# A change to a kernel

A Trainium2 kernel in raw Bass. Each change is traced through the code before it is run; then its result is given, and at the end why.

## The inputs

From the reference program:

~~~python
D_MODEL = 1024
BATCH = 1
SEQ = 512
DEPTH = 1
HEAD_DIM = 64
PLE_DIM = 256
RMS_EPS = 1e-6
DIL_HEADS = 8
DIL_PATTERNS = ((128, 1), (512, 4), (2048, 16))
DIL_BLOCK = 128
NSA_HEADS = 8
NSA_KV_HEADS = 2
CMP_BLOCK = 32
CMP_STRIDE = 16
CMP_HIDDEN = 256
SLC_BLOCK = 64
SLC_TOP_N = 16
SLC_FORCE = 1e9
WIN_SIZE = 512
WIN_BLOCK = 128
NSA_Q_CHUNK = 64
N_EXPERTS = 64
TOP_K = 8
N_GROUPS = 8
TOP_GROUPS = 4
EXPERT_HIDDEN = 256
SHARED_HIDDEN = 256
ROUTED_SCALE = 2.5
MOE_BLOCK = 256
A_WIDTH = DIL_HEADS * HEAD_DIM
B_WIDTH = NSA_HEADS * HEAD_DIM
KV_WIDTH = NSA_KV_HEADS * HEAD_DIM
IN_SIZES = (A_WIDTH, A_WIDTH, A_WIDTH, B_WIDTH, KV_WIDTH, KV_WIDTH, KV_WIDTH, KV_WIDTH, KV_WIDTH, KV_WIDTH, 3 * NSA_HEADS, D_MODEL, D_MODEL)
IN_COLS = sum(IN_SIZES)
kernel_name = "hybrid_dilated_nsa_moe_block"
~~~

The reference program's inputs, by name, type and shape:

~~~text
x: float32 [1, 512, 1024]
p: float32 [1, 1, 512, 256]
g_mix: float32 [1, 1024]
w_in: float32 [1, 1024, 4888]
cmp_pos_k: float32 [1, 32, 64]
cmp_w1_k: float32 [1, 2048, 256]
cmp_b1_k: float32 [1, 256]
cmp_w2_k: float32 [1, 256, 64]
cmp_pos_v: float32 [1, 32, 64]
cmp_w1_v: float32 [1, 2048, 256]
cmp_b1_v: float32 [1, 256]
cmp_w2_v: float32 [1, 256, 64]
w_branch_a: float32 [1, 512, 1024]
w_branch_b: float32 [1, 512, 1024]
w_out: float32 [1, 1024, 1024]
g_ffn: float32 [1, 1024]
w_router: float32 [1, 1024, 64]
router_bias: float32 [1, 64]
w_gate: float32 [1, 64, 1024, 256]
w_up: float32 [1, 64, 1024, 256]
w_down: float32 [1, 64, 256, 1024]
ws_gate: float32 [1, 1024, 256]
ws_up: float32 [1, 1024, 256]
ws_down: float32 [1, 256, 1024]
g_ple: float32 [1, 1024]
w_ple_gate: float32 [1, 1024, 1024]
w_ple: float32 [1, 256, 1024]
g_final: float32 [1024]
~~~

## The kernel

This version passes the check below. Parts that the changes do not touch are left out, as marked.

~~~python
from contextlib import ExitStack
import numpy as np
import concourse.bass as bass
from concourse import mybir
F32 = mybir.dt.float32
F32R = mybir.dt.float32r
I32 = mybir.dt.int32
BF16 = mybir.dt.bfloat16
ALU = mybir.AluOpType
ACT = mybir.ActivationFunctionType
AX_X = mybir.AxisListType.X
P = 128
S = 512
D = 1024
NT = S // P
# ... lines 16 to 56 left out
def layouts(inputs):
# ... lines 58 to 60 left out
    for name, c in PIECES:
        cols = list(range(c, c + DH)) + list(range(c + 4 * DH, c + 5 * DH)) if name in TWO_PARTS else slice(c, c + P)
# ... lines 63 to 121 left out
def build(nc, a, dbg=None):
# ... lines 123 to 128 left out
    with ctx:
# ... lines 130 to 176 left out
        PIECE = {n: i for i, (n, _) in enumerate(pieces)}
# ... lines 178 to 182 left out
        for n, b_ in enumerate(buf_of):
# ... lines 184 to 186 left out
        for n, (name, _) in enumerate(pieces):
# ... lines 188 to 196 left out
        for n, (name, _) in enumerate(pieces):
# ... lines 198 to 258 left out
        last_unit = {p_: max(i for i, u in enumerate(units) if u["pair"] == p_) for p_ in range(8)}
        first_unit = {p_: min(i for i, u in enumerate(units) if u["pair"] == p_) for p_ in range(8)}
# ... lines 261 to 274 left out
        for f, v in enumerate(products):
# ... lines 276 to 280 left out
        for f, v in enumerate(products):
# ... lines 282 to 369 left out
        def front_tensor(pe):
            def part(f, j):
# ... lines 372 to 375 left out
                if v[0] == "wide":
# ... lines 377 to 379 left out
                    for k in range(2 * j, 2 * j + 2):
                        for i, (zx, zw) in enumerate(PASSES):
                            last = nc.tensor.matmul(out[:, :], w6_hl[:, slot_at[n], zw, k, :], x_hl[:, zx, k, :],
                                                    start=k + i == 0, stop=k == KD - 1 and i == 2)
                elif v[0] == "rows":
# ... lines 385 to 388 left out
                    for k in range(4 * (j % 2), 4 * (j % 2) + 4):
                        for i, (zx, zw) in enumerate(PASSES):
                            last = nc.tensor.matmul(out[:, (t % 2) * 256:(t % 2) * 256 + 256], x_hl[:, zx, k, t * P:(t + 1) * P],
                                                    w6_hl[:, slot_at[n]:slot_at[n] + 2, zw, k, :], start=k + i == 0, stop=k == KD - 1 and i == 2)
                else:
                    if j == 0:
                        pe.wait_ge(s_hg, 2)
                    for k in range(2 * j, 2 * j + 2):
                        for i, (zx, zw) in enumerate(PASSES):
# ... lines 398 to 737 left out
            if len(dims) == 3:
                return v.rearrange("p (a b c) -> p a b c", a=dims[0], b=dims[1])
            return v
        full = lambda r: [(r, 0, 128, 0)]
        trio = lambda a_, b_, c_: [[(v, row, 32, row) for row in (0, 32, 64)] + [(c_, 96, 32, 32 * i)] for i, v in enumerate((a_, b_))]
        pair_of = lambda a_, b_: [(a_, 0, 64, 0), (b_, 64, 64, 0)]
        UNITS = "TPPPPTTTTTTTTTTPTTPTTFTT"
        members = [r for r in range(NFULL + 2 * NTRIO) if r != BIGGEST]
        steps, n_full, n_trio, next_small = [], 0, 0, NFULL + 2 * NTRIO
        for u in UNITS:
            if u == "F":
                steps.append(full(BIGGEST + n_full))
                n_full += 1
            elif u == "P":
                steps.append(pair_of(next_small, next_small + 1))
                next_small += 2
            else:
                steps += trio(members[2 * n_trio], members[2 * n_trio + 1], next_small)
                n_trio += 1
                next_small += 1
        assert (n_full, n_trio, next_small) == (NFULL, NTRIO, NE)
        NS = len(steps)
        LEAD = 8
        GROUPS = [list(range(g, min(g + 4, NS))) for g in range(0, NS, 4)]
        first_step, last_step = {}, {}
        for s, u in enumerate(steps):
            for r, _, _, _ in u:
                first_step.setdefault(r, s)
                last_step[r] = s
        load_order = list(range(NPRE)) + sorted((r for r in first_step if r >= NPRE), key=lambda r: (first_step[r], steps[first_step[r]].index([v for v in steps[first_step[r]] if v[0] == r][0])))
        BUFFER = [1, 2, 3, 5, 0, 4]
        IN_HALVES = (4, 5)
        HALF_STEPS = 4
        slot_of, landed_at, landed_gu, before, holder = {}, {}, {}, {}, {}
        for x, r in enumerate(load_order):
            v = x if x < NSLOT else min(holder, key=lambda i: (last_step[holder[i]], i))
            if v in holder:
                before[r] = holder[v]
            landed_at[r] = 16 + (landed_at[before[r]] if r in before else 0)
            landed_gu[r] = (32 if x in IN_HALVES or r in before and last_step[before[r]] < HALF_STEPS else 16) + (landed_gu[before[r]] if r in before else 0)
            slot_of[r], holder[v] = BUFFER[v], r
        loads = sorted([(last_step[before[r]], 0, x, "gate_up") for x, r in enumerate(load_order) if r in before]
                       + [(last_step[before[r]] + 1, 1, x, "down") for x, r in enumerate(load_order) if r in before])
        posm = wk(NE * NT, NE, NT)
        LIST = 6
        tokw = wk(NE * NT * LIST // 2).bitcast(BF16).rearrange("p (c t e) -> p c t e", c=LIST, t=NT)
        wts = wk(NS)
        idx = wk(NS).bitcast(I32)
        dst = wk(NS).bitcast(I32)
        etab = wk(NOV).bitcast(I32)
        ntot = wk(1).bitcast(I32)
        q128 = wk(NOV)
        order = wk(NE).bitcast(I32)
        onehot = wk(NT * CAP // 2).bitcast(BF16).rearrange("p (a b) -> p a b", a=NT)
        listed, place4 = wk(4 * LIST, 4, LIST), wk(4)
        sg, hid = wk(EH), wk(EH)
        hT = wk(2 * CAP, 2, CAP)
        at_moe = at[0]
        assert at_moe <= WORK - 3072, at_moe
        onehot_too = work[:, at_moe + NT * NE:at_moe + NT * NE + NT * CAP // 2].bitcast(BF16).rearrange("p (a b) -> p a b", a=NT)
        sco, sel, selm, rep, wn, pos1 = (wk(NT * NE, NT, NE) for _ in range(6))
        wk16 = lambda n: wk(n // 2).bitcast(BF16)
        mask, smask = (wk16(NT * NE).rearrange("p (a b) -> p a b", a=NT) for _ in range(2))
        ones16, tri16, ident16 = (wk16(P) for _ in range(3))
        above, perm16, e_col16 = wk16(NE), wk16(NE), wk16(2)
        g8 = wk(NT * NG * 8, NT * NG, 8)
        gs, gm, gneg, rank = (wk(NT * NG, NT, NG) for _ in range(4))
        m8 = wk(NT * 8, NT, 8)
        wsum = wk(NT)
        cnt_sb = wk(P)
        keys, perm = (wk(NE) for _ in range(2))
        own_key, my_rank = wk(1), wk(1)
        wnT = wk(NT * P, NT, P)
        maskT = wk16(NT * P).rearrange("p (a b) -> p a b", a=NT)
        assert at[0] <= WORK, at[0]
        tile = C["slot"][:, 0:NOV]
        big = gateT[:, KD + 4:KD + 8, :].rearrange("p a b -> p (a b)")
        pair = big[:, 0:NT * NG * NG].rearrange("p (t a b) -> p t a b", t=NT, a=NG)
        pair2 = big[:, 256:256 + NT * NG * NG].rearrange("p (t a b) -> p t a b", t=NT, a=NG)
        shid = sb("shared_hidden", G0 + 6144, [P, NT, EH])
# ... lines 818 to 825 stand in the diff
        beyond, novT = small[:, 128:384], small[:, 384:512]
        ovs, nov, oven, rank2, rank3 = (small[:, o:o + n] for o, n in ((512, NE), (576, NE), (128, NE), (192, NOV), (224, NOV)))
        gu_at = [X0, X0 + 6144, X0 + 12288, R0, G0, Y0]
        down_at = [X0 + 4096, X0 + 10240, X0 + 16384, R0 + 4096, G0 + 4096, K0 + WORK - 3072]
        raw = [sb(f"gate_up{b}", o, [P, 2, 2048])[:, :, :] for b, o in enumerate(gu_at)]
        Wd = [sb(f"down{b}", o, [P, 2, D])[:, :, :] for b, o in enumerate(down_at)]
        osb_t = sb("rows_out", G0 + 6144, [P, 2, D])
        osb = [osb_t[:, b, :] for b in range(2)]
        xgT = sb("xgT", K0 + WORK - 1024, [P, KD, CAP])[:, :, :]
        xg_t = sb("xg", X0 + 18432, [P, 2, D])
        xg = [xg_t[:, b, :] for b in range(2)]
        cn = ("gu_half sig merged_pe merged mt_hi mt_lo wo_done h_done ms rr xn stored xt_done xt_dve xt_act r_done listing_pe listing_act listing_dve listing_pool "
              "gu_done silu hid hT_pe hT dn_done dn_out tables").split()
        M = {n: sem("m_" + n) for n in cn}
        LISTING = {}
        for engine, done in (("pe", "counts maskT_pe wnT_pe sorted sorted_too pos_pe before_pe offs_pe"), ("act", "sco maskT wnT part0 part1 part2"),
                             ("pool", "rest0 rest1"), ("dve", "mask wn cnt_sb perm perm32 smask order over_pe over")):
            for n, name in enumerate(done.split()):
                LISTING[name] = (M["listing_" + engine], n + 1)
        s_ws, s_wr, s_g2, s_wsd = sem("s_ws"), sem("s_wr"), sem("s_g2"), sem("s_wsd")
        s_raw = [sem(f"s_raw{b}") for b in range(NSLOT)]
        s_wd = [sem(f"s_wd{b}") for b in range(NSLOT)]
        xg_f = [sem(f"s_xg{b}") for b in range(2)]
        stored = [sem(f"s_stored{b}") for b in range(2)]
        dn = "oh list idx xt_pe x_in gu silu hid hT_pe hT dn o_dve o_act".split()
        E = {n: sem("e_" + n) for n in dn}
        s_xz = sem("s_xz")
        BL, BX, BH, BT2, BO = 0, (1, 2), 3, 4, (5, 6)
        def hot_of(s):
            return onehot_too if s in (1, 3) else onehot
        def weight_part(c):
            return tokw[:, 3 + c, :, :]
        def list_products(s, out):
            for r, row, n, _ in steps[s]:
                rows = slice(row, row + n)
                for t in range(NT):
                    last = nc.tensor.matmul(out[rows, :], hot_of(s)[:, t, rows], tokw[:, :, t, r], start=t == 0, stop=t == NT - 1)
            last.then_inc(E["list"], 1)
        def one_hot(dve, s):
            if s >= 2:
                dve.wait_ge(E["list"], s if s > 4 else s - 1)
            pieces = []
            for r, row, n, at_ in steps[s]:
                if pieces and pieces[-1][0] == r:
                    pieces[-1][2] += n
                else:
                    pieces.append([r, row, n, at_])
            for r, row, n, at_ in pieces:
                last = nc.vector.tensor_tensor(hot_of(s)[:, :, row:row + n], C["slot"][:, at_:at_ + n].unsqueeze(1).to_broadcast([P, NT, n]),
                                               posm[:, r, :].unsqueeze(2).to_broadcast([P, NT, n]), ALU.is_equal)
            last.then_inc(E["oh"], 1)
        def take_lists(dve, g, src):
            n, to = len(GROUPS[g]), slice(GROUPS[g][0], GROUPS[g][-1] + 1)
            dve.wait_ge(E["list"], to.stop)
            nc.vector.tensor_copy(listed[:, 0:n, :], src[:, 0:LIST * n].rearrange("p (s c) -> p s c", s=n))
            dve.drain()
            nc.vector.scalar_tensor_tensor(out=place4[:, 0:n], in0=listed[:, 0:n, 0], scalar=float(S), in1=listed[:, 0:n, 1], op0=ALU.add, op1=ALU.add)
            nc.vector.tensor_tensor(listed[:, 0:n, 3], listed[:, 0:n, 3], listed[:, 0:n, 4], ALU.add)
            dve.drain()
            nc.vector.tensor_copy(idx[:, to], place4[:, 0:n])
            nc.vector.scalar_tensor_tensor(out=dst[:, to], in0=place4[:, 0:n], scalar=8.0, in1=listed[:, 0:n, 2], op0=ALU.mult, op1=ALU.add)
            nc.vector.tensor_tensor(wts[:, to], listed[:, 0:n, 3], listed[:, 0:n, 5], ALU.add).then_inc(E["idx"], 1)
        def gather(pool, s):
            if s >= 2:
                pool.wait_ge(E["xt_pe"], 2 * (s - 2) + 2)
            pool.wait_ge(E["idx"], s // 4 + 1)
            nc.gpsimd.indirect_dma_start(out=xg[s % 2], out_offset=None, in_=xn2_d,
                                         in_offset=bass.IndirectOffsetOnAxis(ap=idx[:, s:s + 1], axis=0),
                                         bounds_check=S - 1, oob_is_err=False).then_inc(xg_f[s % 2], 16)
        def load_gate_up(sp, e, r):
            sp.dma_start(raw[slot_of[r]].rearrange("p i n -> p (i n)"), a["w_gate_up"][e]).then_inc(s_raw[slot_of[r]], 16)
        def load_down(sp, e, r):
            sp.dma_start(Wd[slot_of[r]], a["w_down"][0].rearrange("e (p c) n -> e p c n", c=2)[e]).then_inc(s_wd[slot_of[r]], 16)
        def middle_sync(sp):
            for j in range(2, KD):
                load_piece(sp, WO_PIECE + j)
            sp.wait_ge(M["merged"], KD)
            sp.dma_start(wr, chunks(a["w_router"][0])).then_inc(s_wr, 16)
            sp.dma_start(rb, a["router_bias"][0].partition_broadcast(P)).then_inc(s_wr, 16)
            sp.dma_start(gbc2, a["g_ffn"][0].partition_broadcast(P)).then_inc(s_g2, 16)
# ... lines 906 to 946 left out
        def shared_down(pe, t, i, b):
            n = shared_order.index((t, i, b))
# ... lines 949 to 957 left out
        def shared_out(dve, t, i, b):
            dve.wait_ge(M["dn_done"], shared_order.index((t, i, b)) + 1)
# ... lines 960 to 963 left out
        def middle_tensor(pe):
# ... lines 965 to 972 left out
            for m in range(1, KD):
# ... lines 974 to 976 left out
                for i in range(2):
                    for k in range(4 * i, 4 * i + 4):
                        for j, (zx, zw) in enumerate(PASSES):
# ... lines 980 to 982 left out
            def out_proj(t, q, chunks_=range(KD)):
                lo = (2, 4, 0, 2)[q]
                for k in chunks_:
                    for i, (zx, zw) in enumerate(PASSES):
# ... lines 987 to 1295 left out
        def tables_before(dve, g):
            js = slice(16 * g, min(16 * g + 16, NOV))
            n = js.stop - js.start
            cmp_ = jcmp[:, 0:n, :]
            nc.vector.tensor_tensor(cmp_, oven.unsqueeze(1).to_broadcast([P, n, NE]),
                                    tile[:, js].unsqueeze(2).to_broadcast([P, n, NE]), ALU.is_le)
            dve.drain()
            nc.vector.tensor_reduce(rank2[:, js], cmp_, axis=AX_X, op=ALU.add)
            dve.drain()
            nc.vector.tensor_tensor(cmp_, cmp_, nov.unsqueeze(1).to_broadcast([P, n, NE]), ALU.mult)
            dve.drain()
            nc.vector.tensor_reduce(rank3[:, js], cmp_, axis=AX_X, op=ALU.add)
            dve.drain()
# ... lines 1309 to 1324 left out
        x3 = [sb(f"x3_{b}", o, [P, 2, KD, P], F32R) for b, o in enumerate((down6[5], gu6[0]))]
# ... lines 1326 to 1335 left out
        wg_lo = [sb(f"w_gate_lo{k}", o, [P, D], F32R)[:, :] for k, o in enumerate(wg_at)]
        hi_at = [gu6[3] + D * k for k in range(4)] + [down6[3] + D * k for k in range(2)] + [gu6[1] + D * (2 + k) for k in range(2)]
        wg_hi = [sb(f"w_gate_hi{k}", o, [P, D], F32R)[:, :] for k, o in enumerate(hi_at)]
        ring = [sb(f"rows{b}", o, [P, 4, D]) for b, o in enumerate((gu6[4], X0 + 16384, K0 + WORK - 4096, G0 + 4096))]
# ... lines 1340 to 1388 left out
        def experts_sync(sp):
# ... lines 1390 to 1407 left out
            sp.wait_ge(E["list"], 4)
# ... lines 1409 to 1439 left out
            x_of = {x: last_step[r] for x, r in enumerate(load_order)}
# ... lines 1441 to 1458 left out
                if s + 2 < NS:
                    gather(pool, s + 2)
                if s:
                    scatter(s - 1)
            scatter(NS - 1)
        def experts_tensor(pe):
            def move_rows(s):
                pe.wait_ge(xg_f[s % 2], 16 * (s // 2) + 16)
                for half in range(2):
                    gathered_transposes(half, xg[s % 2], E)
            def list_rows(n):
                pe.wait_ge(E["oh"], n + 1)
                o = LIST * (n % 8)
                list_products(n, bank[BL][:, o:o + LIST])
            def down(s):
                pe.wait_ge(E["hT"], s + 1)
                for r, _, _, _ in steps[s]:
                    if first_step[r] == s:
                        pe.wait_ge(s_wd[slot_of[r]], landed_at[r])
                if s:
                    pe.wait_ge(E["o_dve"], s)
                    pe.wait_ge(E["o_act"], s)
                step_down_products(s)
            pe.wait_ge(M["hid"], 3)
            move_rows(0)
            for t in range(2, NT):
                shared_transposes(pe, t)
            pe.wait_ge(M["hT"], 2)
            for s in range(NS):
                pe.wait_ge(E["x_in"], 2 * s + 2)
                for r, _, _, _ in steps[s]:
                    if first_step[r] == s:
                        pe.wait_ge(s_raw[slot_of[r]], landed_gu[r])
                behind_first, behind_turned, behind_rows, behind_shared = lists_in(s)
                gate_up_products(s)
                for n in behind_first + behind_turned:
                    list_rows(n)
                if s + 1 < NS:
                    move_rows(s + 1)
                for n in behind_rows:
                    list_rows(n)
                for v in shared_in.get(s, []):
                    shared_down(pe, *v)
                for n in behind_shared:
                    list_rows(n)
                if s == NS - 1:
                    pe.wait_ge(s_prow, 16)
                    for c in range(2):
                        for t in range(NT):
                            last = nc.tensor.transpose(bank[BX[c]][:, t * P:(t + 1) * P], prow[:, t, c * P:(c + 1) * P], ident)
                    last.then_inc(T["turned"], 1)
                if s:
                    down(s - 1)
                pe.wait_ge(E["hid"], s + 1)
                hidden_transposes(E)
            down(NS - 1)
        def experts_vector(dve):
            def rows_in(s):
                dve.wait_ge(E["xt_pe"], 2 * s + 2)
                nc.vector.tensor_copy(xgT[:, 4:8, :], psv(BX[1], 4, P)).then_inc(E["x_in"], 1)
            def rows_out(s):
                dve.wait_ge(E["dn"], s + 1)
                if s >= 2:
                    dve.wait_ge(stored[s % 2], 16 * (s // 2))
                nc.vector.tensor_scalar(osb[s % 2][:, 0:512], bank[BO[0]][:, :], wts[:, s:s + 1], None, ALU.mult).then_inc(E["o_dve"], 1)
            rows_in(0)
            for s in range(NS):
                if s == 1:
                    take_lists(dve, 1, bank[BL][:, 4 * LIST:8 * LIST])
                for n in [n for part in lists_in(s) for n in part]:
                    one_hot(dve, n)
                n = s + LEAD
                dve.wait_ge(E["silu"], s + 1)
                nc.vector.tensor_tensor(hid, sg, bank[BH][:, EH:2 * EH], ALU.mult).then_inc(E["hid"], 1)
                if s + 1 < NS:
                    rows_in(s + 1)
                if s >= 2 and n < NS and n == GROUPS[n // 4][-1]:
                    o = 4 * LIST * (n // 4 % 2)
                    take_lists(dve, n // 4, bank[BL][:, o:o + 4 * LIST])
                if s:
# ... lines 1539 to 1547 stand in the diff
            rows_out(NS - 1)
        def experts_scalar(act):
            def rows_in(s):
                act.wait_ge(E["xt_pe"], 2 * s + 1)
                nc.scalar.copy(xgT[:, 0:4, :], psv(BX[0], 4, P)).then_inc(E["x_in"], 1)
            def rows_out(s):
                act.wait_ge(E["dn"], s + 1)
                if s >= 2:
                    act.wait_ge(stored[s % 2], 16 * (s // 2))
                nc.scalar.activation(osb[s % 2][:, 512:1024], bank[BO[1]][:, :], ACT.Copy, scale=wts[:, s:s + 1]).then_inc(E["o_act"], 1)
            def round_gate(k):
                act.wait_ge(s_wg[2 if k >= 6 else k // 4], 16)
                nc.scalar.activation(wg_hi[k], wg_raw[k], ACT.Copy, scale=gpk[:, k:k + 1]).then_inc(T["w_hi"], 1)
            rows_in(0)
            for t in range(2, NT):
                shared_turned(act, t)
            for s in range(NS):
                act.wait_ge(E["gu"], s + 1)
                nc.scalar.activation(sg, bank[BH][:, 0:EH], ACT.Silu).then_inc(E["silu"], 1)
                if s + 1 < NS:
                    rows_in(s + 1)
                if s:
                    rows_out(s - 1)
                act.wait_ge(E["hT_pe"], s + 1)
                nc.scalar.copy(hT, psv(BT2, 2, P)).then_inc(E["hT"], 1)
            act.wait_ge(s_gpk, 16)
            act.wait_ge(E["gu"], x_last + 1)
            for k in (6, 7):
                round_gate(k)
            act.wait_ge(T["turned"], 1)
            for c in range(2):
                nc.scalar.copy(pTt[:, c, :], bank[BX[c]][:, :]).then_inc(T["turned_sb"], 1)
            rows_out(NS - 1)
            act.wait_ge(E["dn"], NS - 1)
            for k in range(6):
                round_gate(k)
        V = {n: sem("v_" + n) for n in "dve pe xg gate_up silu down stored".split()}
        OH, IDX, XT_IN, HID, HT_IN, O_ACT = range(1, 7)
        LISTED, XT_OUT, GU, HT_OUT, DN = 1, 3, 4, 5, 6
        for n in ("xt_pe", "hT_pe", "dn"):
            V[n] = V["pe"]
        s_tick2, s_tick3, s_tick5 = sem("s_tick2"), sem("s_tick3"), sem("s_tick5")
        slotq, w_v, idx_v, dst_v = sg[:, 0:CAP], sg[:, CAP:CAP + 1], sg[:, CAP + 1:CAP + 2].bitcast(I32), sg[:, CAP + 2:CAP + 3].bitcast(I32)
        listed1, place1 = listed[:, 0, :], place4[:, 0:2]
        wgu = gate_up[last6[4]]
        def overflow_sync(sp):
            sp.wait_ge(M["tables"], 2)
            more = sp.value_load(ntot[0:1, 0:1], min_val=0, max_val=NOV)
            with sp.If(more > 0):
                sp.wait_ge(E["gu"], NS)
                sp.wait_ge(E["dn"], NS)
                with sp.Fori(0, more) as j:
                    r = sp.value_load(etab[0:1, bass.ds(j, 1)], min_val=0, max_val=NE - 1)
                    e = sp.value_load(order[0:1, bass.ds(r, 1)], min_val=0, max_val=NE - 1)
                    sp.dma_start(raw[last6[4]].rearrange("p i n -> p (i n)"), a["w_gate_up"][e]).then_inc(V["gate_up"], 16)
                    sp.dma_start(Wd[last6[4]], a["w_down"][0].rearrange("e (p c) n -> e p c n", c=2)[e]).then_inc(V["down"], 16)
                    sp.wait_ge(V["stored"], 16 * j + 16)
                    sp.sem_inc(s_tick3, 1)
        def overflow_gpsimd(pool):
            pool.wait_ge(M["tables"], 2)
            more = pool.value_load(ntot[0:1, 0:1], min_val=0, max_val=NOV)
            with pool.If(more > 0):
                for b in range(2):
                    pool.wait_ge(stored[b], 16 * ((NS + 1 - b) // 2))
                with pool.Fori(0, more) as j:
                    pool.wait_ge(V["dve"], 6 * j + IDX)
                    pool.sem_inc(s_tick2, 1)
                    pool.indirect_dma_start(out=xg[0], out_offset=None, in_=xn2_d,
                                            in_offset=bass.IndirectOffsetOnAxis(ap=idx_v, axis=0),
                                            bounds_check=S - 1, oob_is_err=False).then_inc(V["xg"], 16)
                    pool.wait_ge(V["dve"], 6 * j + O_ACT)
                    pool.sem_inc(s_tick2, 1)
                    pool.indirect_dma_start(out=rows_d, out_offset=bass.IndirectOffsetOnAxis(ap=dst_v, axis=0),
                                            in_=osb[0], in_offset=None, bounds_check=8 * S - 1, oob_is_err=False).then_inc(V["stored"], 16)
                    pool.wait_ge(V["stored"], 16 * j + 16)
        def overflow_tensor(pe):
            pe.wait_ge(M["tables"], 2)
            more = pe.value_load(ntot[0:1, 0:1], min_val=0, max_val=NOV)
            with pe.If(more > 0):
                pe.wait_ge(E["o_dve"], NS)
# ... lines 1628 to 1650 left out
        def overflow_vector(dve):
            dve.wait_ge(M["tables"], 2)
            more = dve.value_load(ntot[0:1, 0:1], min_val=0, max_val=NOV)
            with dve.If(more > 0):
                dve.wait_ge(E["list"], NS)
# ... lines 1656 to 1737 left out
        def tail_tensor(pe):
# ... lines 1739 to 1759 left out
            def gate_part(t, i, js):
# ... lines 1761 to 1764 left out
                for k in js:
                    if i == 0 and k % 4 == 0:
                        pe.wait_ge(T["x_lo"], 2 * t + k // 4 + 1)
                    for n, (zx, zw) in enumerate(PASSES):
# ... lines 1769 to 1942 left out
~~~

## The check

Each version is built for the chip and then run in the instruction-level simulator with its race detector on. The run must end, and the outputs must be finite and agree with the reference within bounds. A version can fail by a data race, a semaphore race, a deadlock, NaN or inf, wrong values, a read of memory that it has not written, or a refusal by the build. The simulator fills memory that was never written with NaN and refuses most reads of bytes that still belong to an earlier tile.

## Change 1, to the kernel above

~~~diff
--- before.py
+++ after.py
@@ -818,8 +818,9 @@
         shT = [sb(f"shared_hT{t}", o, [P, 2, P]) for t, o in enumerate((G0 + 7168, place["mfull"][0], place["mfull"][0] + 256, N0))]
         wsd = [sb("w_shared_down0", K0 + (at_moe + 7) // 8 * 8, [P, D]), sb("w_shared_down1", place["dist"][0], [P, D])]
         assert at_moe + 8 + D <= WORK - 3072
-        shared_in = {s: [(s // 2, s % 2, 7)] for s in range(2 * NT)}
-        shared_order = [v for s in range(2 * NT) for v in shared_in[s]]
+        SHARED_STEPS = [1, 2] + list(range(20, 18 + 2 * NT))
+        shared_in = {s: [(i // 2, i % 2, 7)] for i, s in enumerate(SHARED_STEPS)}
+        shared_order = [v for s in SHARED_STEPS for v in shared_in[s]]
         LISTS_IN = {0: ([4], [5], [6], [7]), 1: ([8], [], [9], [])}
         lists_in = lambda s: LISTS_IN.get(s, ([], [], [s + LEAD] if s + LEAD < NS else [], []))
         jcmp = sb("overflow_ends", place["dist"][0], [P, 16, NE])[:, :, :]
@@ -1539,9 +1540,9 @@
                     rows_out(s - 1)
                 for v in shared_in.get(s, []):
                     shared_out(dve, *v)
-                if s in (9, 10):
-                    tables_before(dve, s - 9)
-                if s == 11:
+                if s in (29, 30):
+                    tables_before(dve, s - 29)
+                if s == 31:
                     tables_of_rows(dve)
             for n in range(2):
                 rest_of_gate(n)
~~~

### Trace

1. Hunk one replaces the map that places eight shared-expert products in steps 0..7. It touches `shared_in` and `shared_order`, hence `shT`, `wsd`, PSUM bank 7, `dn_done` and `dn_out`. Hunk two moves `tables_before` from steps 9, 10 to 29, 30 and `tables_of_rows` from 11 to 31. It touches `jcmp`, `rank2`, `rank3`, the tables and `M["tables"]`.

2. Trip count. `UNITS` has 17 T, 6 P and 1 F, so NS = 34 + 6 + 1 = 41. `SHARED_STEPS` is [1, 2, 20, 21, 22, 23, 24, 25], eight entries. Products are (0,0,7) at 1, (0,1,7) at 2, (1,0,7) at 20, and (3,1,7) at 25. All steps are below 41. `shared_order` keeps the same eight tuples in the same order, so `shared_order.index(...)` still gives 0..7. No product is lost, and the counts `+ 1` run 1..8 as before.

3. Can bank 7 deadlock? PE at step 20 runs `shared_down` before `down(19)`. DVE at step 20 runs `rows_out(19)`, waiting `E["dn"]` >= 20, and then `shared_out`, waiting `dn_done` >= 3. PE's product at step 21 can need at most the release of product index 2, which DVE gives at the end of its step 20. Reaching that point needs PE's `down(19)`, already issued in step 20. The same holds at 1 to 2: DVE's release at step 1 needs `down(0)`, issued in PE step 1. Between 2 and 20 nothing is pending. The printed bank names use 0 to 6, leaving 7 apart. No cycle appears among the printed PE and DVE waits.

4. Is `shT[0]` overwritten? It covers G0+7168..G0+7424. `osb[1]` covers G0+7168..G0+8192. The first write of `osb[1]` is `rows_out(1)`, in DVE and ACT step 2. The last read of `shT[0]` is now product (0,1,7) in PE step 2. PE issues `for v in shared_in.get(s, [])` before `down(s - 1)`, that is, before `down(1)`. The writes wait on `dve.wait_ge(E["dn"], s + 1)` with s = 1. `osb[1][:, 0:512]` is the overlapping half and belongs to DVE. The Trainium skill's TensorE page states that MATMULs start and complete in program order, so the completion of `down(1)` covers the shared read. This closes with no step to spare: step 3 would have been late.

5. `shid` covers G0+6144..G0+7168, the same bytes as `osb[0]`. Its last reads are the transposes, ahead of the PE loop, and `rows_out(0)` waits `E["dn"]` >= 1. That place is unchanged by the diff.

6. Do `shT[1..3]` survive to step 25? They sit at `place["mfull"][0]`, +256 and N0. The printed expert buffers stand at X0, R0, G0, Y0 and the K0 work area. No printed writer names `mfull` or N0 after ACT's `shared_turned`. Whether N0 or `mfull` also serves a prefetch for the gate phase depends on `wg_at` and the sync loads, which are left out.

7. `wsd[0]` starts at K0+at_moe rounded up to 8 and holds 1024 words. The assertion ends it by K0+WORK-3072, where `down_at[5]` begins. `onehot_too`, at at_moe+256..at_moe+512, overlaps it, but `hot_of` selects it only for lists 1 and 3. The printed `sp.wait_ge(E["list"], 4)` covers those readers if the `wsd` load stands behind it; the load itself is left out. Lists from 4 on use `onehot`, allocated below at_moe. `idx`, `wts`, `hT`, `hid` and `sg` also lie below at_moe. Longer residence meets no printed writer.

8. `wsd[1]` and `jcmp` both begin at `place["dist"][0]`, and `jcmp` is 16 * 64 = 1024 words. Does the table write hit a pending weight read? The last read is PE step 25. DVE passes `shared_out` at step 25, waiting `dn_done` >= 8, before `if s in (29, 30)`. The write is ordered after it. Leaving the tables at 9 would have destroyed the weights; the second hunk closes that.

9. Table arguments: s - 29 gives 0 and 1, as s - 9 did. `tables_of_rows` follows at 31 on the same engine, after both groups. The printed users of `M["tables"]` are the overflow sections, waiting for 2. Step 31 comes before the loop ends at 40, so DVE still reaches it. Inputs `oven` and `nov` lie in `small`, and no printed expert-step line writes their columns. PE, in its loop to step 40, does not wait on the tables.

10. Does another wait depend on early completion? `experts_sync` is mostly left out. An SP wait on `dn_out` ahead of weight loads used before step 20 would block, and a prefetch into `dist`, `mfull` or N0 timed by an earlier step would race. No printed line shows either. The printed gate work in ACT is after the step loop, with `x_last` and `s_wg` waits; `prow` is read only at step 40.

11. Weighing: values are unchanged, since each product and addition stays in the same relative order. The riskiest printed reuse is `shT[0]` under `osb[1]`, closed by `dve.wait_ge(E["dn"], s + 1)` after PE's earlier shared product. The residual risk is a prefetch or load wait in the unprinted sync code, which would appear as a race or hang. The printed lines forecast a pass.

Verdict before the run: it passes the check (chance of passing: 73 in 100).

### Result

The version passed the check. It also gave the right result on a Trainium2 chip.

## Why change 1 passed

A near version read memory that it had not written, or went out of bounds:

~~~text
RuntimeError: Attempt to read data for sbuf tensor sb_shared_hT0_65 (id: 23) accessed memory that's potentially conflicting with
  - sb_rows_out_84 (line 133, 
~~~

From that version to this one:

~~~diff
--- before.py
+++ after.py
@@ -819,5 +819,5 @@
         wsd = [sb("w_shared_down0", K0 + (at_moe + 7) // 8 * 8, [P, D]), sb("w_shared_down1", place["dist"][0], [P, D])]
         assert at_moe + 8 + D <= WORK - 3072
-        SHARED_STEPS = range(20, 20 + 2 * NT)
+        SHARED_STEPS = [1, 2] + list(range(20, 18 + 2 * NT))
         shared_in = {s: [(i // 2, i % 2, 7)] for i, s in enumerate(SHARED_STEPS)}
         shared_order = [v for s in SHARED_STEPS for v in shared_in[s]]
~~~

The tightest place is `shT[0]`. It starts at `G0 + 7168` and takes 256 words. `osb_t` starts at `G0 + 6144`, so `osb[1]` covers `G0 + 7168` to `G0 + 8192`, on top of it. The first write of `osb[1]` is `rows_out(1)`, in DVE step 2, behind `dve.wait_ge(E["dn"], s + 1)`, that is, 2.

`SHARED_STEPS = [1, 2] + list(range(20, 18 + 2 * NT))` keeps both products of t = 0 at steps 1 and 2. In PE step 2 `shared_down(pe, *v)` stands before `down(s - 1)`, so (0, 1, 7) is issued before `down(1)`. The Trainium skill's TensorE page says MATMULs start and complete in program order, so the second `dn` increment also covers that read.

The near version's `range(20, 20 + 2 * NT)` put (0, 0, 7) and (0, 1, 7) at steps 20 and 21, long after `rows_out(1)`. Its message names this pair: a read of `sb_shared_hT0_65` conflicting with `sb_rows_out_84`. Only that line differs.

The other six products, at 20 to 25, read `shT[1]` to `shT[3]`, placed at `place["mfull"][0]`, 256 words after it, and `N0`; those values are not printed, but the pass shows that no such conflict arose there. `jcmp` shares `place["dist"][0]` with `wsd[1]`; the tables at 29 come after `shared_out` of step 25. The deciding rule is the code's address overlap and issue order, with the skill page for completion.

The trace in hindsight. The forecast was right. Step 4 decided it: it found the overlap of `shT[0]` with `osb[1]`, set the read in PE step 2 before `down(1)`, and said step 3 would be late. The near version's message bears out that hazard. Recounted: 17 T, 6 P and 1 F give 41 steps; `SHARED_STEPS` has eight entries; `jcmp` has 1024 words. Steps 6, 7 and 10 rested partly on left-out lines: loads into `mfull`, N0 or `dist`, the `wsd` load, and SP waits on `dn_out`. The pass settles for the simulator that none of these broke the run, and the chip gave the right result; the lines themselves remain unseen.

To carry over. When reads of a buffer are moved to later steps, find every tensor placed over the same addresses and compare the last moved read with that tensor's first write, including their order inside the step where they meet.
